# A change to a kernel

A Trainium2 kernel in Tile. Each change is traced through the code before it is run; then its result is given, and at the end why.

## The inputs

From the reference program:

~~~python
D_MODEL = 1024
BATCH = 1
SEQ = 256
DEPTH = 1
ATT_HEADS = 8
ATT_HEAD_DIM = 128
ATT_WIDTH = ATT_HEADS * ATT_HEAD_DIM
MOBA_BLOCK = 256
MOBA_TOPK = 3
Q_CHUNK = 128
ROPE_THETA = 500000.0
ROPE_DIM = ATT_HEAD_DIM // 4
GDN_HEADS = 8
GDN_KDIM = 128
GDN_VDIM = 128
GDN_KWIDTH = GDN_HEADS * GDN_KDIM
GDN_VWIDTH = GDN_HEADS * GDN_VDIM
CONV_WIDTH = 4
GDN_CHUNK = 64
EPS = 1e-6
NEG = -1e30
IN_SPLITS = [ATT_WIDTH, ATT_WIDTH, ATT_WIDTH, ATT_WIDTH,
             GDN_KWIDTH, GDN_KWIDTH, GDN_VWIDTH, GDN_VWIDTH,
             GDN_HEADS, GDN_HEADS,
             D_MODEL, D_MODEL]
IN_COLS = int(sum(IN_SPLITS))
IN_OFFSETS = [int(o) for o in np.cumsum(IN_SPLITS)[:-1]]
kernel_name = "moba_gdn_gated_hybrid_block"
_drawn_inputs = setup_inputs
def setup_inputs(seed: int = 0) -> dict:
    key = jax.random.key(seed)
    ks = jax.random.split(key, 12)
    conv_ch = 2 * GDN_KWIDTH + GDN_VWIDTH
    x = jax.random.normal(ks[0], (BATCH, SEQ, D_MODEL), jnp.float32)
    pre_norm_w = 1.0 + 0.05 * jax.random.normal(ks[1], (DEPTH, D_MODEL), jnp.float32)
    w_in = jax.random.normal(ks[2], (DEPTH, D_MODEL, IN_COLS), jnp.float32) * D_MODEL ** -0.5
    conv_w = jax.random.normal(ks[3], (DEPTH, CONV_WIDTH, conv_ch), jnp.float32) * CONV_WIDTH ** -0.5
    a_log = jnp.log(jax.random.uniform(ks[4], (DEPTH, GDN_HEADS), jnp.float32, 1.0, 16.0))
    dt = jnp.exp(jax.random.uniform(ks[5], (DEPTH, GDN_HEADS), jnp.float32,
                                    float(np.log(1e-3)), float(np.log(1e-1))))
    dt_bias = dt + jnp.log(-jnp.expm1(-dt))
    gdn_norm_w = 1.0 + 0.05 * jax.random.normal(ks[6], (DEPTH, GDN_VDIM), jnp.float32)
    w_branch_a = jax.random.normal(ks[7], (DEPTH, ATT_WIDTH, D_MODEL), jnp.float32) * ATT_WIDTH ** -0.5
    w_branch_b = jax.random.normal(ks[8], (DEPTH, GDN_VWIDTH, D_MODEL), jnp.float32) * GDN_VWIDTH ** -0.5
    w_out = jax.random.normal(ks[9], (DEPTH, D_MODEL, D_MODEL), jnp.float32) * D_MODEL ** -0.5
    post_norm_w = 1.0 + 0.05 * jax.random.normal(ks[10], (DEPTH, D_MODEL), jnp.float32)
    return {"x": x, "pre_norm_w": pre_norm_w, "w_in": w_in, "conv_w": conv_w,
            "a_log": a_log, "dt_bias": dt_bias, "gdn_norm_w": gdn_norm_w,
            "w_branch_a": w_branch_a, "w_branch_b": w_branch_b, "w_out": w_out,
            "post_norm_w": post_norm_w}
def setup_inputs(seed=0):
    import zlib
    import numpy as np
    out = dict(_drawn_inputs(seed))
    spreads = {}
    factors = {}
    for name, (base, spread) in spreads.items():
        noise = np.random.default_rng([zlib.crc32(name.encode()), seed]).standard_normal(out[name].shape)
        drawn = base * np.exp(spread * noise) if base else spread * noise
        out[name] = __import__('jax').numpy.asarray(drawn.astype(out[name].dtype))
    for name, factor in factors.items():
        out[name] = (out[name] * factor).astype(out[name].dtype)
    return out
~~~

## The kernel

This version passes the check below.

~~~python
from contextlib import ExitStack
import numpy as np
import concourse.bass as bass
import concourse.tile as tile
from concourse import mybir
from concourse._compat import with_exitstack
F32 = mybir.dt.float32
F32R = mybir.dt.float32r
I32 = mybir.dt.int32
AF = mybir.ActivationFunctionType
OP = mybir.AluOpType
P = 128
S = 256
D = 1024
H = 8
KT = D // P
NT = S // P
CW = 256
EPS = 1e-6
NEG = -1.0e30
ROPE_THETA = 500000.0
HALF = 16
QA, KA, VA, ZA, QB, KB, VB, ZB = [1024 * i for i in range(8)]
BD = 8192
GA = 8208
GB = 9232
@with_exitstack
def tile_moba_gdn_block(
    ctx: ExitStack,
    tc: tile.TileContext,
    x: bass.AP,
    pre_w: bass.AP,
    w_in: bass.AP,
    conv_w: bass.AP,
    a_log: bass.AP,
    dt_bias: bass.AP,
    gdn_w: bass.AP,
    w_a: bass.AP,
    w_b: bass.AP,
    w_out: bass.AP,
    post_w: bass.AP,
    c_sq: bass.AP,
    c_rope: bass.AP,
    out: bass.AP,
):
    nc = tc.nc
    clk = {"V": 0.0, "A": 0.0, "G": 0.0, "T": 0.0, "D": 0.0}
    cur = [0.0]
    frompe = [False]
    def run(e, cost, lat=0.16):
        s = max(clk[e], 0.0 if e == "T" and frompe[0] else cur[0])
        clk[e] = s + cost
        cur[0] = clk[e] + lat
        frompe[0] = e == "T"
    def at(t):
        cur[0] = t
        frompe[0] = False
    def size(ap):
        n = 1
        for d in ap.shape[1:]:
            n *= d
        return n
    def cost_v(op, n):
        if op in ("tensor_copy", "tensor_scalar"):
            return 0.13 + n / 1500.0
        if op == "reciprocal":
            return 0.07 + n * 0.0065
        return (0.13 if op == "scalar_tensor_tensor" else 0.07) + n / 960.0
    def cost_a(op, n):
        return 0.15 + n / 1200.0
    def cost_g(op, n):
        return 0.12 + n / 470.0 if op != "memset" else 0.1 + n / 1000.0
    class Eng:
        def __init__(self, e, eng, cost):
            self.e, self.eng, self.cost = e, eng, cost
        def __getattr__(self, op):
            fn = getattr(self.eng, op)
            def call(out, *a, **k):
                run(self.e, self.cost(op, size(out)))
                return fn(out, *a, **k)
            return call
    V = Eng("V", nc.vector, cost_v)
    A = Eng("A", nc.scalar, cost_a)
    G = Eng("G", nc.gpsimd, cost_g)
    class PE:
        def matmul(self, out, l, r, **k):
            one = l.dtype == F32R
            run("T", max(0.107, size(out) / 2350.0) if one else max(0.215, size(out) / 590.0), 0.25)
            nc.tensor.matmul(out, l, r, **k)
        def transpose(self, out, i, d):
            run("T", 0.11, 0.25)
            nc.tensor.transpose(out, i, d)
    T = PE()
    def dma(q, dst, src, after=False):
        if q is nc.gpsimd:
            run("G", 1.05, 0.0)
        s = max(clk["D"], cur[0])
        n = size(dst) * 4 * dst.shape[0]
        clk["D"] = s + n / 330000.0
        cur[0] = clk["D"] + 2.4
        q.dma_start(dst, src)
    cst = ctx.enter_context(tc.tile_pool(name="cst", bufs=1))
    big = ctx.enter_context(tc.tile_pool(name="big", bufs=9))
    dp = ctx.enter_context(tc.tile_pool(name="dp", bufs=24))
    wp = ctx.enter_context(tc.tile_pool(name="wp", bufs=4))
    tmp = ctx.enter_context(tc.tile_pool(name="tmp", bufs=2))
    psP = ctx.enter_context(tc.tile_pool(name="psP", bufs=3, space=bass.MemoryType.PSUM))
    psM = ctx.enter_context(tc.tile_pool(name="psM", bufs=5, space=bass.MemoryType.PSUM))
    dr = ctx.enter_context(tc.tile_pool(name="dr", bufs=1, space=bass.MemoryType.DRAM))
    ctx.enter_context(tc.manual_schedule())
    def bigt(name, dt=F32):
        return big.tile([P, 2048], dt, tag="big", name=name)
    def dt_(name, dt=F32):
        return dp.tile([P, 2, 256], dt, tag="d", name=name)
    def f(ap):
        return ap.bitcast(F32)
    def act(o, i, fn, **kw):
        A.activation(o, i, fn, **kw)
    tasks = []
    banks = [5]
    def tick():
        keep = cur[0], frompe[0]
        for e in list(tasks):
            if e[0] <= clk["T"]:
                step(e)
        cur[0], frompe[0] = keep
    def step(e):
        at(e[0])
        try:
            d = next(e[1])
            e[0] = clk["T"] + d if d else cur[0]
        except StopIteration:
            tasks.remove(e)
    def spawn(gen, first=True):
        keep = cur[0], frompe[0]
        e = [cur[0], gen]
        tasks.append(e)
        if first:
            step(e)
        cur[0], frompe[0] = keep
    def take(name):
        while banks[0] == 0:
            yield 0.3
        banks[0] -= 1
        return psM.tile([P, 512], F32, tag="m", name=name)
    def give():
        banks[0] += 1
    def until(cond):
        while not cond():
            yield 0.3
    flags = {}
    def done(k):
        flags[k] = cur[0]
    def need(*ks):
        while not all(k in flags for k in ks):
            yield 0.3
        t = max(flags[k] for k in ks)
        at(max(t, cur[0]))
        while clk["T"] < t:
            yield
    def drain(*ks):
        n = 0
        while not all(k in flags for k in ks):
            tick()
            clk["T"] += 0.2
            n += 1
            assert n < 5000, "stuck"
    xf = x.rearrange("b (t p) d -> p (b t) d", p=P)
    x0 = bigt("x0").rearrange("p (t d) -> p t d", t=NT)
    for t in range(NT):
        dma(nc.sync, x0[:, t, :], xf[:, t, :])
    sq = cst.tile([P, 768], F32, name="sq")
    dma(nc.scalar, sq[:, 0:128], c_sq[:, 0:128])
    par = cst.tile([P, 128], F32, name="par")
    G.memset(par, 0.0)
    dma(nc.scalar, par[97:105, :], pre_w.rearrange("o (k p) -> (o k) p", p=P))
    dma(nc.scalar, par[0:96, :], conv_w.rearrange("o w (b c) -> (o w b) c", c=P))
    dma(nc.scalar, par[96:97, :], gdn_w)
    dma(nc.gpsimd, sq[:, 128:768], c_sq[:, 128:768])
    ident = sq[:, 0:128]
    tri = sq[:, 128:256]
    mkl = sq[:, 256:384]
    mku = sq[:, 384:512]
    amask = sq[:, 512:768]
    rbd = cst.tile([P, KT, 16], F32, name="rbd")
    dma(nc.gpsimd, rbd, w_in.rearrange("(k p) c -> p k c", p=P)[:, :, BD:BD + 16])
    dtb = cst.tile([P, 2, 8], F32, name="dtb")
    dma(nc.gpsimd, dtb[:, 0, :], dt_bias.to_broadcast([P, H]))
    dma(nc.gpsimd, dtb[:, 1, :], a_log.to_broadcast([P, H]))
    ones = cst.tile([P, 2], F32, name="ones")
    G.memset(ones, 1.0)
    slots = []
    def add(kind, i, src, c0):
        slots.append((kind, i, src, c0))
    def pair(kind, o, n, src=w_in):
        for j in range(2):
            add(kind, 2 * n + j, src, o + (2 * n + j) * P)
    for n in range(4):
        pair("kb", KB, n)
        pair("qb", QB, n)
        pair("va", VA, n)
    for n in range(4):
        pair("qa", QA, n)
        pair("vb", VB, n)
        pair("zb", ZB, n)
    for k, o in (("ka", KA), ("za", ZA), ("ga", GA), ("gb", GB)):
        for n in range(4):
            pair(k, o, n)
    for n in range(8):
        add("wa", n, w_a, n * P)
        add("wb", n, w_b, n * P)
    for n in range(4):
        pair("wo", 0, n, w_out)
    NS = len(slots)
    LA = 3
    raws, wts, natw = {}, {}, {}
    def load(i):
        if i < NS:
            kind, n, src, c0 = slots[i]
            r = wp.tile([P, KT, P], F32, tag="raw", bufs=5, name=f"raw{i}")
            at(clk["T"])
            dma(nc.sync, r, src.rearrange("(k p) c -> p k c", p=P)[:, :, c0:c0 + P])
            raws[i] = r
            done(f"raw{i}")
    def prep(i):
        kind, n, src, c0 = slots[i]
        yield from need(f"raw{i}")
        r = raws.pop(i)
        if kind in ("va", "wo"):
            if n % 2 == 0:
                natw[kind, n // 2] = [bigt(f"{kind}{w}{n}", F32R).rearrange("p (k c) -> p k c", k=KT) for w in "hl"]
            c = slice((n % 2) * P, (n % 2) * P + P)
            hi, lo = (a[:, :, c] for a in natw[kind, n // 2])
        else:
            hi = wp.tile([P, KT, P], F32R, tag="hi", name=f"hi{i}")
            lo = wp.tile([P, KT, P], F32R, tag="lo", name=f"lo{i}")
            wts[i] = (hi, lo)
        act(hi, r, AF.Copy)
        yield
        if i < 48 and i % 3 == 2:
            G.tensor_tensor(lo, r, f(hi), op=OP.subtract)
        else:
            V.tensor_sub(lo, r, f(hi))
        done(f"w{i}")
        load(i + 5)
    def projT(i, rh, rl, name):
        hi, lo = wts.pop(i)
        ps = psP.tile([P, S], F32, tag="pj", name=name)
        c = 0
        for k in range(KT):
            for a, b in ((hi, rh), (hi, rl), (lo, rh)):
                T.matmul(ps, a[:, k, :], b(k), start=(c == 0), stop=(c == 3 * KT - 1))
                c += 1
                if c % 3 == 0 and c < 24:
                    tick()
        return ps
    def projN(lh, ll, t, wh, wl, name):
        ps = psP.tile([P, S], F32, tag="pj", name=name)
        c = 0
        for k in range(KT):
            for a, b in ((lh, wh), (ll, wh), (lh, wl)):
                T.matmul(ps, a(k)[:, t * P:(t + 1) * P], b[:, k, :], start=(c == 0), stop=(c == 3 * KT - 1))
                c += 1
                if c % 3 == 0 and c < 24:
                    tick()
        return ps
    def rsqrt(dst, src, n, name):
        a = tmp.tile([P, 2, 16], F32, tag="rsq", name=name)
        y, u = a[:, 0, :n], a[:, 1, :n]
        V.tensor_scalar(y.bitcast(I32), src.bitcast(I32), -0.5, float(0x5F3759DF), op0=OP.mult, op1=OP.add)
        for it in range(3):
            V.scalar_tensor_tensor(u, y, -0.5, y, op0=OP.mult, op1=OP.mult)
            V.tensor_mul(u, u, src)
            V.scalar_tensor_tensor(dst if it == 2 else y, u, 1.5, y, op0=OP.add, op1=OP.mult)
    for i in range(5):
        load(i)
    ss = cst.tile([P, 8], F32, name="ss")
    hn = bigt("hn").rearrange("p (t d) -> p t d", t=NT)
    act(hn[:, 0, :], x0[:, 0, :], AF.Square, accum_out=ss[:, 0:1])
    V.scalar_tensor_tensor(hn[:, 1, :], x0[:, 1, :], 1.0, x0[:, 1, :], op0=OP.mult, op1=OP.mult,
                           accum_out=ss[:, 1:2])
    V.tensor_scalar(ss[:, 2:4], ss[:, 0:2], 1.0 / D, EPS, op0=OP.mult, op1=OP.add)
    rsqrt(ss[:, 4:6], ss[:, 2:4], 2, "rx")
    banks[0] -= 1
    ps = psM.tile([P, 512], F32, tag="m", name="parT")
    T.transpose(ps[:, 0:128], par, ident)
    parT = cst.tile([P, 105], F32, name="parT")
    V.tensor_copy(parT, ps[:, 0:105])
    give()
    cw = parT[:, 0:96].rearrange("p (w b) -> p w b", w=4)
    gdnw = parT[:, 96:97]
    Hh = bigt("Hh", F32R).rearrange("p (k s) -> p k s", k=KT)
    Hl = bigt("Hl", F32R).rearrange("p (k s) -> p k s", k=KT)
    hh, hl = (lambda k: Hh[:, k, :]), (lambda k: Hl[:, k, :])
    for cq in range(4):
        c = slice(cq * 256, (cq + 1) * 256)
        V.tensor_scalar(hn[:, 0, c], x0[:, 0, c], ss[:, 4:5], None, op0=OP.mult)
        act(hn[:, 1, c], x0[:, 1, c], AF.Copy, scale=ss[:, 5:6])
        ps = psM.tile([P, 512], F32, tag="m", name=f"hT{cq}").rearrange("p (k s) -> p k s", k=2)
        for kk in range(2):
            for t in range(NT):
                k = cq * 2 + kk
                T.transpose(ps[:, kk, t * P:(t + 1) * P], hn[:, t, k * P:(k + 1) * P], ident)
        for kk in range(2):
            k = cq * 2 + kk
            pw_ = parT[:, 97 + k:98 + k]
            act(Hh[:, k, :], ps[:, kk, :], AF.Copy, scale=pw_)
            V.scalar_tensor_tensor(Hl[:, k, :], ps[:, kk, :], pw_, f(Hh[:, k, :]), op0=OP.mult, op1=OP.subtract)
    for i in range(LA):
        spawn(prep(i))
    sm = cst.tile([P, 20, 16], F32, name="sm")
    def sv(i):
        return sm[:, i, :].rearrange("p (t h) -> p t h", t=NT)
    (BETA, GG, GN, EG, EGL, K2, Q2, RK, RKB, CC, CE, T0, T1, T2, T3, F_, SSO, NCE) = range(18)
    Grow = bigt("Grow").rearrange("p (u s) -> p u s", u=16)
    def betadecay():
        hbd = cst.tile([P, KT, 16], F32R, name="hbd")
        lbd = cst.tile([P, KT, 16], F32R, name="lbd")
        act(hbd, rbd, AF.Copy)
        V.tensor_sub(lbd, rbd, f(hbd))
        yield
        psb = yield from take("psbd")
        i = 0
        for k in range(KT):
            for a, b in ((hbd, Hh), (hbd, Hl), (lbd, Hh)):
                T.matmul(psb[0:16, 0:S], a[:, k, :], b[:, k, :], start=(i == 0), stop=(i == 3 * KT - 1))
                i += 1
        bdT = cst.tile([16, S], F32, name="bdT")
        V.tensor_copy(bdT, psb[0:16, 0:S])
        yield
        for t in range(NT):
            T.transpose(psb[:, 256 + t * 16:256 + (t + 1) * 16], bdT[:, t * P:(t + 1) * P], ident[0:16, 0:16])
        bd = cst.tile([P, NT, 16], F32, name="bd")
        V.tensor_copy(bd, psb[:, 256:288])
        yield
        act(sv(BETA), bd[:, :, 0:8], AF.Exp, scale=-1.0)
        ea = cst.tile([P, 1, 8], F32, name="ea")
        act(ea[:, 0, :], dtb[:, 1, :], AF.Exp)
        V.tensor_tensor(sv(T0), bd[:, :, 8:16], dtb[:, 0:1, :].to_broadcast([P, NT, 8]), op=OP.add)
        V.tensor_scalar(sv(T1), sv(T0), 0.0, -1.0, op0=OP.max, op1=OP.mult)
        V.tensor_scalar(sv(T2), sv(T0), 0.0, None, op0=OP.min)
        V.tensor_tensor(sv(T2), sv(T2), sv(T1), op=OP.add)
        act(sv(T2), sv(T2), AF.Exp)
        yield
        V.tensor_scalar(sv(BETA), sv(BETA), 1.0, None, op0=OP.add)
        V.reciprocal(sv(BETA), sv(BETA))
        V.tensor_scalar(sv(T3), sv(T2), 2.0, None, op0=OP.add)
        V.reciprocal(sv(T0), sv(T3))
        V.tensor_mul(sv(T2), sv(T2), sv(T0))
        V.tensor_mul(sv(T3), sv(T2), sv(T2))
        V.tensor_scalar(sv(T0), sv(T3), 1.0 / 15.0, None, op0=OP.mult)
        for c in (13, 11, 9, 7, 5, 3):
            V.scalar_tensor_tensor(sv(T0), sv(T0), 1.0 / c, sv(T3), op0=OP.add, op1=OP.mult)
        V.scalar_tensor_tensor(sv(T0), sv(T0), 1.0, sv(T2), op0=OP.add, op1=OP.mult)
        V.scalar_tensor_tensor(sv(T1), sv(T0), -2.0, sv(T1), op0=OP.mult, op1=OP.add)
        V.tensor_tensor(sv(GG), sv(T1), ea.to_broadcast([P, NT, 8]), op=OP.mult)
        yield
        for t in range(NT):
            T.matmul(psb[:, 300 + t * 8:308 + t * 8], tri, sv(GG)[:, t, :], start=True, stop=True)
        V.tensor_copy(sm[:, GN, :], psb[:, 300:316])
        yield
        T.transpose(psb[0:16, 320:448], sm[:, GN, :], ident)
        gT = cst.tile([16, P], F32, name="gT")
        V.tensor_copy(gT, psb[0:16, 320:448])
        give()
        dg = dr.tile([16, P], F32, name="dg")
        dma(nc.gpsimd, dg, gT)
        dma(nc.gpsimd, Grow.rearrange("p u s -> p (u s)"),
                            dg.rearrange("u s -> (u s)").rearrange("(o n) -> o n", o=1).to_broadcast([P, 2048]))
        done("grow")
        act(sm[:, EG, :], sm[:, GN, :], AF.Exp)
        yield
        V.tensor_tensor(sm[:, EGL, :], Grow[:, :, 127], sm[:, GN, :], op=OP.subtract)
        yield
        act(sm[:, EGL, :], sm[:, EGL, :], AF.Exp)
    kq = [dt_(f"kq{h}").rearrange("p a (b s) -> p a b s", b=2) for h in range(H)]
    AV = [None] * H
    va = bigt("va").rearrange("p (t d) -> p t d", t=NT)
    Mall = bigt("Mall").rearrange("p (u s) -> p u s", u=16)
    Mv = Mall.rearrange("p (t h) s -> p t h s", t=NT)
    Gv = Grow.rearrange("p (t h) s -> p t h s", t=NT)
    def conv(ps, blk, dst, name, then=None):
        acc = tmp.tile([P, S], F32, tag="w1", bufs=10, name=f"acc{name}")
        th = tmp.tile([P, S], F32, tag="w1", bufs=10, name=f"th{name}")
        act(acc, ps, AF.Copy, scale=cw[:, 3, blk:blk + 1])
        for w in (2, 1, 0):
            sh = 3 - w
            V.scalar_tensor_tensor(acc[:, sh:], ps[:, :S - sh], cw[:, w, blk:blk + 1], acc[:, sh:],
                                   op0=OP.mult, op1=OP.add)
        yield
        act(th, acc, AF.Tanh, scale=0.5)
        yield
        V.scalar_tensor_tensor(dst, th.rearrange("p (t s) -> p t s", t=NT), 1.0,
                               acc.rearrange("p (t s) -> p t s", t=NT), op0=OP.add, op1=OP.mult)
        done(name)
        if then is not None:
            yield from then
    psq = psM.tile([P, 512], F32, tag="m", name="psq")
    def unit(h):
        yield from need("grow", f"k{h}", f"q{h}")
        us = slice(h, 16, 8)
        sqt = tmp.tile([P, 2, P], F32, tag="w1", bufs=10, name=f"sqt{h}")
        G.tensor_tensor(sqt, kq[h][:, :, 1, :], kq[h][:, :, 1, :], op=OP.mult)
        e = tmp.tile([P, 3, 2, P], F32, tag="E", bufs=2, name=f"E{h}")
        gb = sm[:, GN, us].unsqueeze(2).to_broadcast([P, 2, P])
        G.tensor_tensor(e[:, 2], Grow[:, us, :], gb, op=OP.subtract)
        G.tensor_tensor(e[:, 0:2], e[:, 2].unsqueeze(1).to_broadcast([P, 2, 2, P]),
                        sq[:, 256:512].rearrange("p (m s) -> p m s", m=2).unsqueeze(2).to_broadcast([P, 2, 2, P]),
                        op=OP.add)
        yield
        ps_ = yield from take(f"kk{h}")
        ps = ps_.rearrange("p (t s) -> p t s", t=NT)
        for t in range(NT):
            T.matmul(ps[:, t, :], kq[h][:, t, 0, :], kq[h][:, t, :, :], start=True, stop=True)
        yield
        AV[h] = dt_(f"AV{h}").rearrange("p a (t s) -> p a t s", t=NT)
        for t in range(NT):
            u = t * 8 + h
            V.scalar_tensor_tensor(Mall[:, u, :], ps[:, t, 0:128], 1.0, ident, op0=OP.mult, op1=OP.mult,
                                   accum_out=sm[:, K2, u:u + 1])
            T.matmul(psq[:, 2 * u:2 * u + 2], sqt[:, t, :], ones, start=True, stop=True)
        act(e[:, 0], e[:, 0], AF.Exp, scale=-1.0)
        act(e[:, 1], e[:, 1], AF.Exp)
        yield
        V.tensor_tensor(Mall[:, us, :], ps[:, :, 0:128], e[:, 0], op=OP.mult)
        V.tensor_tensor(AV[h][:, 0], ps[:, :, 128:256], e[:, 1], op=OP.mult)
        give()
        eg = tmp.tile([P, P], F32, tag="w1", bufs=10, name=f"eg{h}")
        act(eg, Grow[:, 8 + h, :], AF.Exp)
        G.tensor_tensor(kq[h][:, 1, 1, :], kq[h][:, 1, 1, :], eg, op=OP.mult)
        done(f"unit{h}")
    DT = [None]
    def inverses():
        yield from need(*[f"unit{h}" for h in range(H)])
        V.tensor_scalar(sm[:, T0, :], sm[:, K2, :], 4.0 * EPS, None, op0=OP.add)
        rsqrt(sm[:, RK, :], sm[:, T0, :], 16, "rk")
        V.tensor_mul(sm[:, RKB, :], sm[:, RK, :], sm[:, BETA, :])
        V.tensor_mul(sm[:, CC, :], sm[:, RK, :], sm[:, RKB, :])
        V.scalar_tensor_tensor(sm[:, NCE, :], sm[:, CC, :], -1.0, sm[:, EG, :], op0=OP.mult, op1=OP.mult)
        V.tensor_scalar(sm[:, RKB, :], sm[:, RKB, :], 0.5, None, op0=OP.mult)
        done("rkb")
        V.tensor_scalar(sm[:, Q2, :], psq[:, 0:32].rearrange("p (u o) -> p u o", o=2)[:, :, 0], EPS * 128.0,
                        EPS * 128.0 * 4.0 * EPS, op0=OP.mult, op1=OP.add)
        give()
        for u in range(16):
            V.tensor_scalar(Mall[:, u, :], Mall[:, u, :], sm[:, CC, u:u + 1], None, op0=OP.mult)
        dN = dr.tile([4, 16, 32, 32], F32, name="dN")
        for b in range(4):
            dma(nc.gpsimd, dN[b].rearrange("u i j -> i u j"), Mall[32 * b:32 * b + 32, :, 32 * b:32 * b + 32])
        NT_ = bigt("NtTt")
        Nt = NT_[:, 0:1024].rearrange("p (i j) -> p i j", i=32)
        Tt = NT_[:, 1024:1536].rearrange("p (c i) -> p c i", c=16)
        op = NT_[:, 1536:2048].rearrange("p (c i) -> p c i", c=16)
        dma(nc.gpsimd, Tt.rearrange("p c i -> p (c i)"), c_rope[:, 512:1024])
        for hf in range(2):
            dma(nc.gpsimd, Nt[64 * hf:64 * hf + 64].rearrange("p i j -> p (i j)"),
                                dN.rearrange("b u i j -> (b u) (i j)"))
        for b in range(4):
            G.memset(Mall[32 * b:32 * b + 32, :, 32 * b:32 * b + 32], 0.0)
        DT[0] = bigt("DT").rearrange("p (u s) -> p u s", u=16)
        G.memset(DT[0], 0.0)
        yield
        for j in range(31):
            n = 31 - j
            V.tensor_tensor(op[:, :, :n], Tt[:, :, j:j + 1].to_broadcast([P, 16, n]),
                            Nt[:, j + 1:32, j].unsqueeze(1).to_broadcast([P, 16, n]), op=OP.mult)
            V.tensor_tensor(Tt[:, :, j + 1:32], Tt[:, :, j + 1:32], op[:, :, :n], op=OP.subtract)
            yield
        dT = dr.tile([2, 4, 16, 16, 32], F32, name="dT")
        dma(nc.gpsimd, dT.rearrange("f b u c i -> (f b u) (c i)"), Tt.rearrange("p c i -> p (c i)"))
        for b in range(4):
            for hf in range(2):
                dma(nc.gpsimd, DT[0][32 * b + 16 * hf:32 * b + 16 * hf + 16, :, 32 * b:32 * b + 32],
                                    dT[hf, b].rearrange("u c i -> c u i"))
        yield
        done("dt")
    def vnat(h, v2):
        yield
        ps = yield from take(f"vT{h}")
        for t in range(NT):
            T.transpose(ps[:, t * P:(t + 1) * P], v2[:, t, :], ident)
        yield from need("rkb")
        yield
        for t in range(NT):
            u = t * 8 + h
            act(AV[h][:, 1, t, :], ps[:, t * P:(t + 1) * P], AF.Copy, scale=sm[:, RKB, u:u + 1])
        give()
        done(f"vs{h}")
    zs = [None] * H
    def zgate(dst, ps, name):
        th = tmp.tile([P, S], F32, tag="w1", bufs=10, name=f"thz{name}")
        act(th, ps, AF.Tanh, scale=0.5)
        yield
        V.scalar_tensor_tensor(dst, th, 1.0, ps, op0=OP.add, op1=OP.mult)
        done(f"z{name}")
    running = [0]
    def head(h):
        yield from need("dt", f"vs{h}")
        yield from until(lambda: running[0] < 3)
        running[0] += 1
        u0, u1 = h, 8 + h
        us = slice(h, 16, 8)
        Vs = AV[h][:, 1]
        AT = AV[h][:, 0]
        ps = yield from take(f"dl{h}")
        for t in range(NT):
            T.matmul(ps[:, t * P:(t + 1) * P], Mall[:, t * 8 + h, :], DT[0][:, t * 8 + h, :], start=True, stop=True)
        T.transpose(ps[:, 256:384], kq[h][:, 0, 0, :], ident)
        T.matmul(ps[:, 384:512], DT[0][:, u0, :], Vs[:, 0, :], start=True, stop=True)
        act(Mall[:, us, :], ps[:, 0:256].rearrange("p (t s) -> p t s", t=NT), AF.Copy)
        xz = tmp.tile([P, P], F32, tag="xz", bufs=4, name=f"xz{h}a")
        V.tensor_copy(xz, ps[:, 384:512])
        kd = tmp.tile([P, P], F32, tag="kd", bufs=3, name=f"kd{h}")
        act(kd, ps[:, 256:384], AF.Copy, scale=sm[:, EGL, u0:u0 + 1])
        yield
        def iters(u, xz, nm):
            xc = xz
            for it in range(3):
                T.matmul(ps[:, P * it:P * it + P], Mall[:, u, :], xc, start=True, stop=True)
                xn = tmp.tile([P, P], F32, tag="xn", bufs=6, name=f"xn{h}{nm}{it}")
                V.tensor_tensor(xn, xz, ps[:, P * it:P * it + P], op=OP.subtract)
                xc = xn
                yield
            return xc
        vn0 = yield from iters(u0, xz, "a")
        T.matmul(ps[:, 384:512], kd, vn0, start=True, stop=True)
        S1 = tmp.tile([P, P], F32, tag="S1", bufs=3, name=f"S1{h}")
        act(S1, ps[:, 384:512], AF.Copy)
        T.matmul(ps[:, 0:128], AT[:, 0, :], vn0, start=True, stop=True)
        jk = tmp.tile([P, P], F32, tag="w1", bufs=10, name=f"jk{h}")
        act(Vs[:, 0, :], ps[:, 0:128], AF.Copy)
        yield
        T.matmul(ps[:, 128:256], kq[h][:, 1, 0, :], S1, start=True, stop=True)
        V.scalar_tensor_tensor(Vs[:, 1, :], ps[:, 128:256], sm[:, NCE, u1:u1 + 1], Vs[:, 1, :],
                               op0=OP.mult, op1=OP.add)
        act(jk, Vs[:, 0, :], AF.Square, accum_out=sm[:, SSO, u0:u0 + 1])
        yield
        T.matmul(ps[:, 384:512], DT[0][:, u1, :], Vs[:, 1, :], start=True, stop=True)
        xz = tmp.tile([P, P], F32, tag="xz", bufs=4, name=f"xz{h}b")
        V.tensor_copy(xz, ps[:, 384:512])
        yield
        vn1 = yield from iters(u1, xz, "b")
        T.matmul(ps[:, 384:512], kq[h][:, 1, 1, :], S1, start=True, stop=False)
        T.matmul(ps[:, 384:512], AT[:, 1, :], vn1, start=False, stop=True)
        act(Vs[:, 1, :], ps[:, 384:512], AF.Copy)
        give()
        running[0] -= 1
        yield
        act(jk, Vs[:, 1, :], AF.Square, accum_out=sm[:, SSO, u1:u1 + 1])
        done(f"o{h}")
    yb = [None] * H
    ya = [None] * H
    def hilo(y, src):
        act(y[:, 0, :], src, AF.Copy)
        G.tensor_tensor(y[:, 1, :], src, f(y[:, 0, :]), op=OP.subtract)
    def ybtask():
        yield from need(*[f"o{h}" for h in range(H)])
        V.scalar_tensor_tensor(sm[:, T0, :], sm[:, SSO, :], 1.0 / 128.0, sm[:, Q2, :], op0=OP.mult, op1=OP.add)
        rsqrt(sm[:, F_, :], sm[:, T0, :], 16, "rf")
        V.tensor_scalar(sm[:, F_, :], sm[:, F_, :], 0.5, None, op0=OP.mult)
        yield
        for h in range(H):
            ps = yield from take(f"oT{h}")
            Vs = AV[h][:, 1]
            for t in range(NT):
                u = t * 8 + h
                V.tensor_scalar(Vs[:, t, :], Vs[:, t, :], sm[:, F_, u:u + 1], None, op0=OP.mult)
            yield
            for t in range(NT):
                T.transpose(ps[:, t * P:(t + 1) * P], Vs[:, t, :], ident)
            y = tmp.tile([P, S], F32, tag="w1", bufs=10, name=f"yb_{h}")
            V.scalar_tensor_tensor(y, ps[:, 0:S], gdnw, zs[h][:, 0, :], op0=OP.mult, op1=OP.mult)
            give()
            yb[h] = dt_(f"yb{h}", F32R)
            hilo(yb[h], y)
            yield
        done("yb")
    qa = [None]
    ka = [None]
    def ropetask():
        yield from need(*[f"qa{h}" for h in range(H)], *[f"ka{h}" for h in range(H)])
        rope = cst.tile([P, 2, S], F32, name="rope")
        dma(nc.gpsimd, rope.rearrange("p a s -> p (a s)"), c_rope[:, 0:512])
        dq = dr.tile([2, 8, 32, S], F32, name="dq")
        dq2 = dr.tile([2, 8, 32, S], F32, name="dq2")
        rt_ = bigt("rt").rearrange("p (i w s) -> p i w s", i=4, w=2)
        rt = [rt_[:, i] for i in range(4)]
        for w, a in enumerate((qa[0], ka[0])):
            dma(nc.gpsimd, dq[w].rearrange("h r s -> r h s"), a[0:32, :, :])
        for w in range(2):
            for a in range(2):
                dma(nc.gpsimd, rt[a][:, w, :], dq[w, :, 16 * a:16 * a + 16, :])
        yield
        cosb = rope[:, 0:1, :].to_broadcast([P, 2, S])
        sinb = rope[:, 1:2, :].to_broadcast([P, 2, S])
        G.tensor_tensor(rt[2], rt[0], cosb, op=OP.mult)
        G.tensor_tensor(rt[3], rt[1], sinb, op=OP.mult)
        G.tensor_tensor(rt[2], rt[2], rt[3], op=OP.subtract)
        G.tensor_tensor(rt[3], rt[0], sinb, op=OP.mult)
        G.tensor_tensor(rt[0], rt[1], cosb, op=OP.mult)
        G.tensor_tensor(rt[3], rt[3], rt[0], op=OP.add)
        for w in range(2):
            for a in range(2):
                dma(nc.gpsimd, dq2[w, :, 16 * a:16 * a + 16, :], rt[2 + a][:, w, :])
        for w, a in enumerate((qa[0], ka[0])):
            dma(nc.gpsimd, a[0:32, :, :], dq2[w].rearrange("h r s -> r h s"))
        yield
        done("rope")
    SC = 128.0 ** -0.5
    arun = [0]
    def att(h):
        yield from need("rope", f"za{h}")
        yield from until(lambda: arun[0] < 2)
        arun[0] += 1
        q, k = qa[0][:, h, :], ka[0][:, h, :]
        ps = yield from take(f"s{h}")
        T.matmul(ps[:, 0:128], q[:, 0:128], k[:, 0:128], start=True, stop=True)
        T.matmul(ps[:, 128:384], q[:, 128:256], k, start=True, stop=True)
        pp = tmp.tile([P, 768], F32, tag="E", bufs=2, name=f"p{h}")
        p = pp[:, 0:384]
        mx = tmp.tile([P, 8], F32, tag="mx", name=f"mx{h}")
        ab = ((0, 128), (128, 384))
        for t, (a, b) in enumerate(ab):
            V.tensor_tensor_reduce(p[:, a:b], ps[:, a:b], amask[:, 256 - (b - a):256], 1.0, NEG, op0=OP.add, op1=OP.max,
                                   accum_out=mx[:, t:t + 1])
        V.tensor_scalar(mx[:, 2:4], mx[:, 0:2], -SC, None, op0=OP.mult)
        yield
        for t, (a, b) in enumerate(ab):
            act(p[:, a:b], p[:, a:b], AF.Exp, scale=SC, bias=mx[:, 2 + t:3 + t], accum_out=mx[:, 4 + t:5 + t])
        yield
        V.reciprocal(mx[:, 6:8], mx[:, 4:6])
        for t, (a, b) in enumerate(ab):
            V.tensor_scalar(p[:, a:b], p[:, a:b], mx[:, 6 + t:7 + t], None, op0=OP.mult)
        yield
        for i in range(3):
            T.transpose(ps[:, i * P:(i + 1) * P], p[:, i * P:(i + 1) * P], ident)
        pe = pp[:, 384:768]
        act(pe, ps[:, 0:384], AF.Copy)
        yield
        hs = slice(h * P, (h + 1) * P)
        T.matmul(ps[:, 0:256], va[:, 0, hs], pe[:, 0:256], start=True, stop=False)
        T.matmul(ps[:, 128:256], va[:, 1, hs], pe[:, 256:384], start=False, stop=True)
        y = tmp.tile([P, S], F32, tag="w1", bufs=10, name=f"ya_{h}")
        V.scalar_tensor_tensor(y, ps[:, 0:256], 0.5, zs[h][:, 1, :], op0=OP.mult, op1=OP.mult)
        give()
        ya[h] = dt_(f"ya{h}", F32R)
        hilo(ya[h], y)
        arun[0] -= 1
        done(f"ya{h}")
    tg = [None] * KT
    mt = {}
    mHL = [None, None]
    def merge(n, pa, pb):
        m, y = pa, pb
        yield
    def outn(n, t, ps):
        yield
    spawn(betadecay())
    for h in range(H):
        spawn(unit(h), False)
    spawn(inverses(), False)
    for h in range(H):
        spawn(head(h), False)
    spawn(ybtask(), False)
    spawn(ropetask(), False)
    for h in range(H):
        spawn(att(h), False)
    xr = pwt = None
    ob = None
    fo = cst.tile([P, 2, 16], F32, name="fo")
    of = out.rearrange("b (t p) d -> p (b t) d", p=P)
    def final(t, n, ps):
        c = slice(n * 256, n * 256 + 256)
        jk = tmp.tile([P, S], F32, tag="w1", bufs=10, name=f"jo{t}{n}")
        act(jk, ps, AF.Square, accum_out=fo[:, t, n:n + 1])
        V.tensor_tensor(ob[:, t, c], ps, pwt[:, c], op=OP.mult)
        if n == 3:
            V.tensor_reduce(fo[:, t, 4:5], fo[:, t, 0:4], axis=mybir.AxisListType.X, op=OP.add)
            V.tensor_scalar(fo[:, t, 5:6], fo[:, t, 4:5], 1.0 / D, 4.0 * EPS, op0=OP.mult, op1=OP.add)
            rsqrt(fo[:, t, 6:7], fo[:, t, 5:6], 1, f"ro{t}")
            for q in range(2):
                c = slice(q * 512, q * 512 + 512)
                V.scalar_tensor_tensor(ob[:, t, c], ob[:, t, c], fo[:, t, 6:7], xr[:, t, c], op0=OP.mult, op1=OP.add)
                dma(nc.sync if q == 0 else nc.scalar, of[:, t, c], ob[:, t, c])
    for i, (kind, n, src, c0) in enumerate(slots):
        if i + LA < NS:
            spawn(prep(i + LA))
        drain(f"w{i}")
        at(flags[f"w{i}"])
        if kind == "wa" and n == 0:
            drain("yb", *[f"ya{h}" for h in range(H)])
        if kind in ("kb", "qb", "vb"):
            ps = projT(i, hh, hl, f"p{kind}{n}")
            if kind == "kb":
                spawn(conv(ps, 8 + n, kq[n][:, :, 0, :], f"k{n}"))
            elif kind == "qb":
                spawn(conv(ps, n, kq[n][:, :, 1, :], f"q{n}"))
            else:
                v2 = tmp.tile([P, NT, P], F32, tag="w1", bufs=10, name=f"v2{n}")
                spawn(conv(ps, 16 + n, v2, f"v{n}", vnat(n, v2)))
        elif kind in ("zb", "za"):
            w = 0 if kind == "zb" else 1
            ps = projT(i, hh, hl, f"p{kind}{n}")
            if w == 0:
                zs[n] = dt_(f"zs{n}")
            spawn(zgate(zs[n][:, w, :], ps, kind[1] + str(n)))
        elif kind in ("qa", "ka"):
            dst = qa if kind == "qa" else ka
            if n == 0:
                dst[0] = bigt(kind).rearrange("p (k s) -> p k s", k=KT)
            ps = projT(i, hh, hl, f"p{kind}{n}")
            act(dst[0][:, n, :], ps, AF.Copy)
            done(f"{kind}{n}")
        elif kind == "va":
            if n % 2 == 1:
                wh, wl = natw.pop((kind, n // 2))
                for t in range(NT):
                    ps = projN(hh, hl, t, wh, wl, f"pva{n}{t}")
                    act(va[:, t, (n // 2) * 256:(n // 2) * 256 + 256], ps, AF.Copy)
                    if t == 0:
                        tick()
        elif kind in ("ga", "gb"):
            w = 0 if kind == "ga" else 1
            if w == 0:
                tg[n] = dt_(f"tg{n}")
            ps = projT(i, hh, hl, f"p{kind}{n}")
            act(tg[n][:, w, :], ps, AF.Tanh, scale=0.5)
        elif kind == "wa":
            ps = projT(i, lambda k: ya[k][:, 0, :], lambda k: ya[k][:, 1, :], f"pwa{n}")
            m = tmp.tile([P, S], F32, tag="w1", bufs=10, name=f"m{n}")
            V.scalar_tensor_tensor(m, tg[n][:, 0, :], 1.0, ps, op0=OP.add, op1=OP.mult)
        elif kind == "wb":
            ps = projT(i, lambda k: yb[k][:, 0, :], lambda k: yb[k][:, 1, :], f"pwb{n}")
            y = tmp.tile([P, S], F32, tag="w1", bufs=10, name=f"my{n}")
            V.scalar_tensor_tensor(y, tg[n][:, 1, :], 1.0, ps, op0=OP.add, op1=OP.mult)
            G.tensor_tensor(y, y, m, op=OP.add)
            if n == 0:
                mH = bigt("mH", F32R).rearrange("p (k s) -> p k s", k=KT)
                mL = bigt("mL", F32R).rearrange("p (k s) -> p k s", k=KT)
                xr = bigt("xr").rearrange("p (t d) -> p t d", t=NT)
                dma(nc.gpsimd, xr, xf)
                pwt = bigt("pwt")[:, 0:D]
                dma(nc.gpsimd, pwt, post_w.to_broadcast([P, D]))
            act(mH[:, n, :], y, AF.Copy)
            V.tensor_sub(mL[:, n, :], y, f(mH[:, n, :]))
        elif kind == "wo":
            mh, ml = (lambda k: mH[:, k, :]), (lambda k: mL[:, k, :])
            if n == 1:
                ob = bigt("ob").rearrange("p (t d) -> p t d", t=NT)
            todo = {1: [(0, 0), (1, 0)], 3: [(0, 1), (1, 1)], 5: [], 7: [(0, 2), (0, 3), (1, 2), (1, 3)]}.get(n, [])
            for t, c in todo:
                wh, wl = natw["wo", c]
                ps = projN(mh, ml, t, wh, wl, f"po{t}{c}")
                final(t, c, ps)
                tick()
        tick()
_INS = ["x", "pre_norm_w", "w_in", "conv_w", "a_log", "dt_bias", "gdn_norm_w", "w_branch_a", "w_branch_b", "w_out",
        "post_norm_w"]
_FLAT = {"w_in": (D, 10256), "w_branch_a": (D, D), "w_branch_b": (D, D), "w_out": (D, D)}
_OUTS = [((1, S, D), "float32")]
def _constants():
    i = np.arange(P)
    sq = np.zeros((P, 896), np.float32)
    sq[:, 0:128] = np.eye(P)
    sq[:, 128:256] = i[:, None] <= i[None, :]
    sq[:, 256:384] = np.where(i[:, None] > i[None, :], 0.0, 1e30)
    sq[:, 384:512] = np.where(i[:, None] <= i[None, :], 0.0, -1e30)
    sq[:, 640:768] = np.where(i[:, None] >= i[None, :], 0.0, NEG)
    rope = np.zeros((P, 1024), np.float32)
    inv = np.power(np.float32(ROPE_THETA), -np.arange(HALF, dtype=np.float32) * np.float32(2.0 / 32))
    ang = np.arange(S, dtype=np.float32)[None, :] * inv.astype(np.float32)[i % HALF][:, None]
    rope[:, 0:256] = np.cos(ang)
    rope[:, 256:512] = np.sin(ang)
    tt = np.zeros((P, 16, 32), np.float32)
    for p in range(P):
        for c in range(16):
            tt[p, c, 16 * (p // 64) + c] = 1.0
    rope[:, 512:1024] = tt.reshape(P, 512)
    return {"c_sq": sq, "c_rope": rope}
def kernel(**inputs):
    import concourse.bacc as _bacc
    from concourse.bass_utils import run_bass_kernel_spmd as _run
    nc = _bacc.Bacc("TRN2", target_bir_lowering=False, num_devices=1)
    arrays, args = {}, []
    vals = {}
    for name in _INS:
        a = np.ascontiguousarray(inputs[name])
        if name in _FLAT:
            a = a.reshape(_FLAT[name])
        vals[name] = a
    vals.update(_constants())
    for name, a in vals.items():
        arrays[f"in_{name}_dram"] = a
        args.append(nc.dram_tensor(f"in_{name}_dram", a.shape, mybir.dt.from_np(a.dtype), kind="ExternalInput").ap())
    for i, (shape, dtype) in enumerate(_OUTS):
        dt = mybir.dt.from_np(np.dtype(dtype))
        args.append(nc.dram_tensor(f"out_{i}_dram", shape, dt, kind="ExternalOutput").ap())
    with tile.TileContext(nc) as tc:
        tile_moba_gdn_block(tc, *args)
    r = _run(nc, [arrays], core_ids=[0])
    return r.results[0]["out_0_dram"]
~~~

## The check

Each version is built for the chip and then run in the instruction-level simulator with its race detector on. The run must end, and the outputs must be finite and agree with the reference within bounds. A version can fail by a data race, a semaphore race, a deadlock, NaN or inf, wrong values, a read of memory that it has not written, or a refusal by the build. The simulator fills memory that was never written with NaN and refuses most reads of bytes that still belong to an earlier tile. Tile gives a tile its slot at its first write; tiles of one tag take their slots in the order in which the code first writes them, while other ready work may be reordered; a deadlock over slots is found when the kernel is built.

## Change 1, to the kernel above

~~~diff
--- before.py
+++ after.py
@@ -47,14 +47,17 @@
     clk = {"V": 0.0, "A": 0.0, "G": 0.0, "T": 0.0, "D": 0.0}
     cur = [0.0]
     frompe = [False]
+    dbase = [None]
     def run(e, cost, lat=0.16):
         s = max(clk[e], 0.0 if e == "T" and frompe[0] else cur[0])
         clk[e] = s + cost
         cur[0] = clk[e] + lat
         frompe[0] = e == "T"
+        dbase[0] = None
     def at(t):
         cur[0] = t
         frompe[0] = False
+        dbase[0] = None
     def size(ap):
         n = 1
         for d in ap.shape[1:]:
@@ -91,13 +94,16 @@
             run("T", 0.11, 0.25)
             nc.tensor.transpose(out, i, d)
     T = PE()
-    def dma(q, dst, src, after=False):
+    def dma(q, dst, src):
+        base = cur[0] if dbase[0] is None else dbase[0]
         if q is nc.gpsimd:
-            run("G", 1.05, 0.0)
-        s = max(clk["D"], cur[0])
-        n = size(dst) * 4 * dst.shape[0]
-        clk["D"] = s + n / 330000.0
-        cur[0] = clk["D"] + 2.4
+            clk["G"] = max(clk["G"], base) + 1.05
+        n = size(dst) * 4 * dst.shape[0] / 330000.0
+        clk["D"] = max(clk["D"], clk["T"])
+        end = max(clk["D"], base) + n
+        clk["D"] += n
+        at(max(end + 2.4, cur[0]))
+        dbase[0] = base
         q.dma_start(dst, src)
     cst = ctx.enter_context(tc.tile_pool(name="cst", bufs=1))
     big = ctx.enter_context(tc.tile_pool(name="big", bufs=9))
@@ -111,6 +117,7 @@
     def bigt(name, dt=F32):
         return big.tile([P, 2048], dt, tag="big", name=name)
     def dt_(name, dt=F32):
+        slots_d[0] -= 1
         return dp.tile([P, 2, 256], dt, tag="d", name=name)
     def f(ap):
         return ap.bitcast(F32)
@@ -118,6 +125,10 @@
         A.activation(o, i, fn, **kw)
     tasks = []
     banks = [5]
+    slots_d = [24]
+    def room():
+        while slots_d[0] < 1:
+            yield 0.3
     def tick():
         keep = cur[0], frompe[0]
         for e in list(tasks):
@@ -167,16 +178,15 @@
             assert n < 5000, "stuck"
     xf = x.rearrange("b (t p) d -> p (b t) d", p=P)
     x0 = bigt("x0").rearrange("p (t d) -> p t d", t=NT)
-    for t in range(NT):
-        dma(nc.sync, x0[:, t, :], xf[:, t, :])
+    dma(nc.sync, x0[:, 0, :], xf[:, 0, :])
+    dma(nc.sync, x0[:, 1, :], xf[:, 1, :])
     sq = cst.tile([P, 768], F32, name="sq")
-    dma(nc.scalar, sq[:, 0:128], c_sq[:, 0:128])
+    dma(nc.sync, sq[:, 0:128], c_sq[:, 0:128])
     par = cst.tile([P, 128], F32, name="par")
     G.memset(par, 0.0)
-    dma(nc.scalar, par[97:105, :], pre_w.rearrange("o (k p) -> (o k) p", p=P))
-    dma(nc.scalar, par[0:96, :], conv_w.rearrange("o w (b c) -> (o w b) c", c=P))
-    dma(nc.scalar, par[96:97, :], gdn_w)
-    dma(nc.gpsimd, sq[:, 128:768], c_sq[:, 128:768])
+    dma(nc.sync, par[97:105, :], pre_w.rearrange("o (k p) -> (o k) p", p=P))
+    dma(nc.gpsimd, par[0:96, :], conv_w.rearrange("o w (b c) -> (o w b) c", c=P))
+    dma(nc.gpsimd, par[96:97, :], gdn_w)
     ident = sq[:, 0:128]
     tri = sq[:, 128:256]
     mkl = sq[:, 256:384]
@@ -187,6 +197,7 @@
     dtb = cst.tile([P, 2, 8], F32, name="dtb")
     dma(nc.gpsimd, dtb[:, 0, :], dt_bias.to_broadcast([P, H]))
     dma(nc.gpsimd, dtb[:, 1, :], a_log.to_broadcast([P, H]))
+    dma(nc.gpsimd, sq[:, 128:768], c_sq[:, 128:768])
     ones = cst.tile([P, 2], F32, name="ones")
     G.memset(ones, 1.0)
     slots = []
@@ -272,21 +283,35 @@
             V.scalar_tensor_tensor(u, y, -0.5, y, op0=OP.mult, op1=OP.mult)
             V.tensor_mul(u, u, src)
             V.scalar_tensor_tensor(dst if it == 2 else y, u, 1.5, y, op0=OP.add, op1=OP.mult)
+    def rsqrt1(jobs, name):
+        t = [tmp.tile([P, 4], F32, tag=f"rs{i}", name=f"{name}{i}") for i in range(len(jobs))]
+        for a, (d, s_, sc, ad) in zip(t, jobs):
+            V.tensor_scalar(a[:, 0:1], s_, sc, ad, op0=OP.mult, op1=OP.add)
+        for a in t:
+            V.tensor_scalar(a[:, 1:2].bitcast(I32), a[:, 0:1].bitcast(I32), -0.5, float(0x5F3759DF), op0=OP.mult,
+                            op1=OP.add)
+        for a in t:
+            V.tensor_scalar(a[:, 0:1], a[:, 0:1], -0.5, None, op0=OP.mult)
+        for it in range(3):
+            for a in t:
+                V.scalar_tensor_tensor(a[:, 2:3], a[:, 1:2], a[:, 0:1], a[:, 1:2], op0=OP.mult, op1=OP.mult)
+            for a, (d, *_) in zip(t, jobs):
+                V.scalar_tensor_tensor(d if it == 2 else a[:, 1:2], a[:, 2:3], 1.5, a[:, 1:2], op0=OP.add,
+                                       op1=OP.mult)
     for i in range(5):
         load(i)
-    ss = cst.tile([P, 8], F32, name="ss")
+    ss = [cst.tile([P, 4], F32, name=f"ss{t}") for t in range(NT)]
     hn = bigt("hn").rearrange("p (t d) -> p t d", t=NT)
-    act(hn[:, 0, :], x0[:, 0, :], AF.Square, accum_out=ss[:, 0:1])
+    at(4.0)
+    act(hn[:, 0, :], x0[:, 0, :], AF.Square, accum_out=ss[0][:, 0:1])
+    at(6.0)
     V.scalar_tensor_tensor(hn[:, 1, :], x0[:, 1, :], 1.0, x0[:, 1, :], op0=OP.mult, op1=OP.mult,
-                           accum_out=ss[:, 1:2])
-    V.tensor_scalar(ss[:, 2:4], ss[:, 0:2], 1.0 / D, EPS, op0=OP.mult, op1=OP.add)
-    rsqrt(ss[:, 4:6], ss[:, 2:4], 2, "rx")
-    banks[0] -= 1
+                           accum_out=ss[1][:, 0:1])
+    rsqrt1([(s_[:, 1:2], s_[:, 0:1], 1.0 / D, EPS) for s_ in ss], "rx")
     ps = psM.tile([P, 512], F32, tag="m", name="parT")
     T.transpose(ps[:, 0:128], par, ident)
     parT = cst.tile([P, 105], F32, name="parT")
     V.tensor_copy(parT, ps[:, 0:105])
-    give()
     cw = parT[:, 0:96].rearrange("p (w b) -> p w b", w=4)
     gdnw = parT[:, 96:97]
     Hh = bigt("Hh", F32R).rearrange("p (k s) -> p k s", k=KT)
@@ -294,20 +319,20 @@
     hh, hl = (lambda k: Hh[:, k, :]), (lambda k: Hl[:, k, :])
     for cq in range(4):
         c = slice(cq * 256, (cq + 1) * 256)
-        V.tensor_scalar(hn[:, 0, c], x0[:, 0, c], ss[:, 4:5], None, op0=OP.mult)
-        act(hn[:, 1, c], x0[:, 1, c], AF.Copy, scale=ss[:, 5:6])
-        ps = psM.tile([P, 512], F32, tag="m", name=f"hT{cq}").rearrange("p (k s) -> p k s", k=2)
-        for kk in range(2):
-            for t in range(NT):
-                k = cq * 2 + kk
-                T.transpose(ps[:, kk, t * P:(t + 1) * P], hn[:, t, k * P:(k + 1) * P], ident)
-        for kk in range(2):
-            k = cq * 2 + kk
-            pw_ = parT[:, 97 + k:98 + k]
-            act(Hh[:, k, :], ps[:, kk, :], AF.Copy, scale=pw_)
-            V.scalar_tensor_tensor(Hl[:, k, :], ps[:, kk, :], pw_, f(Hh[:, k, :]), op0=OP.mult, op1=OP.subtract)
-    for i in range(LA):
-        spawn(prep(i))
+        V.tensor_scalar(hn[:, 0, c], x0[:, 0, c], ss[0][:, 1:2], None, op0=OP.mult)
+        act(hn[:, 1, c], x0[:, 1, c], AF.Copy, scale=ss[1][:, 1:2])
+    for k in range(KT):
+        if k % 2 == 0:
+            ps = psM.tile([P, 512], F32, tag="m", name=f"hT{k}")
+        else:
+            ps = psP.tile([P, S], F32, tag="pj", name=f"hT{k}")
+        for t in range(NT):
+            T.transpose(ps[:, t * P:(t + 1) * P], hn[:, t, k * P:(k + 1) * P], ident)
+        pw_ = parT[:, 97 + k:98 + k]
+        act(Hh[:, k, :], ps[:, 0:S], AF.Copy, scale=pw_)
+        V.scalar_tensor_tensor(Hl[:, k, :], ps[:, 0:S], pw_, f(Hh[:, k, :]), op0=OP.mult, op1=OP.subtract)
+        if k in (3, 5, 7):
+            spawn(prep(k // 2 - 1))
     sm = cst.tile([P, 20, 16], F32, name="sm")
     def sv(i):
         return sm[:, i, :].rearrange("p (t h) -> p t h", t=NT)
@@ -344,15 +369,22 @@
         yield
         V.tensor_scalar(sv(BETA), sv(BETA), 1.0, None, op0=OP.add)
         V.reciprocal(sv(BETA), sv(BETA))
+        yield
         V.tensor_scalar(sv(T3), sv(T2), 2.0, None, op0=OP.add)
         V.reciprocal(sv(T0), sv(T3))
+        yield
         V.tensor_mul(sv(T2), sv(T2), sv(T0))
+        yield
         V.tensor_mul(sv(T3), sv(T2), sv(T2))
+        yield
         V.tensor_scalar(sv(T0), sv(T3), 1.0 / 15.0, None, op0=OP.mult)
         for c in (13, 11, 9, 7, 5, 3):
             V.scalar_tensor_tensor(sv(T0), sv(T0), 1.0 / c, sv(T3), op0=OP.add, op1=OP.mult)
+            yield
         V.scalar_tensor_tensor(sv(T0), sv(T0), 1.0, sv(T2), op0=OP.add, op1=OP.mult)
+        yield
         V.scalar_tensor_tensor(sv(T1), sv(T0), -2.0, sv(T1), op0=OP.mult, op1=OP.add)
+        yield
         V.tensor_tensor(sv(GG), sv(T1), ea.to_broadcast([P, NT, 8]), op=OP.mult)
         yield
         for t in range(NT):
@@ -465,7 +497,8 @@
             V.tensor_tensor(op[:, :, :n], Tt[:, :, j:j + 1].to_broadcast([P, 16, n]),
                             Nt[:, j + 1:32, j].unsqueeze(1).to_broadcast([P, 16, n]), op=OP.mult)
             V.tensor_tensor(Tt[:, :, j + 1:32], Tt[:, :, j + 1:32], op[:, :, :n], op=OP.subtract)
-            yield
+            if j < 4 or j % 2 == 0:
+                yield
         dT = dr.tile([2, 4, 16, 16, 32], F32, name="dT")
         dma(nc.gpsimd, dT.rearrange("f b u c i -> (f b u) (c i)"), Tt.rearrange("p c i -> p (c i)"))
         for b in range(4):
@@ -487,6 +520,7 @@
         give()
         done(f"vs{h}")
     zs = [None] * H
+    zsuse = [0] * H
     def zgate(dst, ps, name):
         th = tmp.tile([P, S], F32, tag="w1", bufs=10, name=f"thz{name}")
         act(th, ps, AF.Tanh, scale=0.5)
@@ -544,6 +578,7 @@
         T.matmul(ps[:, 384:512], AT[:, 1, :], vn1, start=False, stop=True)
         act(Vs[:, 1, :], ps[:, 384:512], AF.Copy)
         give()
+        slots_d[0] += 1
         running[0] -= 1
         yield
         act(jk, Vs[:, 1, :], AF.Square, accum_out=sm[:, SSO, u1:u1 + 1])
@@ -571,6 +606,9 @@
             y = tmp.tile([P, S], F32, tag="w1", bufs=10, name=f"yb_{h}")
             V.scalar_tensor_tensor(y, ps[:, 0:S], gdnw, zs[h][:, 0, :], op0=OP.mult, op1=OP.mult)
             give()
+            zsuse[h] += 1
+            slots_d[0] += 1 + (zsuse[h] == 2)
+            yield from room()
             yb[h] = dt_(f"yb{h}", F32R)
             hilo(yb[h], y)
             yield
@@ -643,6 +681,9 @@
         y = tmp.tile([P, S], F32, tag="w1", bufs=10, name=f"ya_{h}")
         V.scalar_tensor_tensor(y, ps[:, 0:256], 0.5, zs[h][:, 1, :], op0=OP.mult, op1=OP.mult)
         give()
+        zsuse[h] += 1
+        slots_d[0] += zsuse[h] == 2
+        yield from room()
         ya[h] = dt_(f"ya{h}", F32R)
         hilo(ya[h], y)
         arun[0] -= 1
@@ -676,8 +717,7 @@
         V.tensor_tensor(ob[:, t, c], ps, pwt[:, c], op=OP.mult)
         if n == 3:
             V.tensor_reduce(fo[:, t, 4:5], fo[:, t, 0:4], axis=mybir.AxisListType.X, op=OP.add)
-            V.tensor_scalar(fo[:, t, 5:6], fo[:, t, 4:5], 1.0 / D, 4.0 * EPS, op0=OP.mult, op1=OP.add)
-            rsqrt(fo[:, t, 6:7], fo[:, t, 5:6], 1, f"ro{t}")
+            rsqrt1([(fo[:, t, 6:7], fo[:, t, 4:5], 1.0 / D, 4.0 * EPS)], f"ro{t}")
             for q in range(2):
                 c = slice(q * 512, q * 512 + 512)
                 V.scalar_tensor_tensor(ob[:, t, c], ob[:, t, c], fo[:, t, 6:7], xr[:, t, c], op0=OP.mult, op1=OP.add)
@@ -722,6 +762,11 @@
         elif kind in ("ga", "gb"):
             w = 0 if kind == "ga" else 1
             if w == 0:
+                for _ in range(5000):
+                    if slots_d[0] > 0:
+                        break
+                    tick()
+                    clk["T"] += 0.2
                 tg[n] = dt_(f"tg{n}")
             ps = projT(i, hh, hl, f"p{kind}{n}")
             act(tg[n][:, w, :], ps, AF.Tanh, scale=0.5)
~~~

### Trace

1. Hunks in order.
   - `run`, `at`, `dma`: host-side clock model gets `dbase`; the `after` argument goes. This alters only when generators step, hence emission order.
   - `dt_`, `slots_d = [24]`, `room()`: a counter for tag "d" (24 slots).
   - Initial loads: `sq`, `par` pieces change queue and order.
   - `rsqrt1`: new tags "rs0", "rs1", [P,4] F32, default 2 buffers.
   - `ss` becomes two [P,4] tiles; the `banks` decrement and `give()` around `parT` both go.
   - The hT loop: one bank per k, alternating psM and psP; `prep` spawned at k = 3, 5, 7.
   - `betadecay`: more yields. `inverses`: fewer yields.
   - `head`, `ybtask`, `att`, `ga`: `slots_d` and `zsuse` updates and waits.
   - `final`: `rsqrt1` replaces `rsqrt`.

2. Names. Is `slots_d` bound before `dt_` runs? The first call is `kq = [dt_(...)]`, after `slots_d = [24]`. `zsuse` is made before any head or att task is stepped. No remaining call passes `after=`. `dbase` is mutated by index, so no scope error.

3. Initial loads. `G.memset(par, 0.0)` covers all 128 rows; three DMAs then write rows 97:105, 0:96 and 96. They are disjoint, and Tile orders each after the memset and before `T.transpose(ps[:, 0:128], par, ident)`. `ident` is `sq[:, 0:128]`, loaded on sync; columns 128:768 arrive from the gpsimd queue before `tri`, the masks or `amask` are read, by Tile's dependency. Nothing unwritten is read.

4. `rsqrt1`. For x = s·sc+ad: column 0 = x, column 1 = the bit estimate from -0.5·bits + 0x5F3759DF, then column 0 = -x/2. Each trip: column 2 = (y·(-x/2))·y, then y = (column 2 + 1.5)·y. That is Newton's step, the same algebra as `rsqrt`. The magic line precedes the halving, so it reads x itself. On the third trip it writes `d`: `ss[t][:, 1:2]`, or `fo[:, t, 6:7]`. Column 3 is never read. Consumers read `ss[0][:, 1:2]` and `ss[1][:, 1:2]`. Values agree. Operands are SBUF [P,1] fp32, legal on the Vector engine.

5. hT loop. k=0: psM, two transposes into columns 0:128 and 128:256; k=1: psP [P,256]; k=7: psP. Does the second transpose's flag destroy the first's data? The Trainium skill (PSUM) says clearing touches status bits, not data, so `ps[:, 0:S]` holds both. Reads follow at once, so psM holds at most `parT` plus four hT tiles = 5 and psP 4 tiles over 3 slots, each released by reads emitted before the next allocation of need. `k // 2 - 1` gives 0, 1, 2 at k = 3, 5, 7: three preps, equal to LA. Closed.

6. `banks`. Before: 5-1+1 = 5. After: 5. `psq` is still uncounted until `inverses` calls `give()`, leaving 6 counted for 5 real. Can six be held? Heads hold at most 3 (`running`), att at most 2 (`arun`), and `ybtask` needs every `o{h}`, so it holds one only when no head does. Vnats precede att, since rope needs `ka7` at slot 55 or so while vb ends before 48. The maximum is 5. Before `rkb`, `psq` leaves four for units and vnats; the units stay staggered because each puts about 2.6 of G cost ahead of its `take`, and the first vb is slot 26, after q7 at slot 21. This rests on the timing model.

7. Does the changed timing break anything else? Emission order is a topological order of data dependences, so a faster or slower model cannot by itself form a cycle; only slot waits whose release is emitted later can. `grow` loses one 2.4 and one 1.05 because both DMAs share `base`, and the added yields cost at most a tick (about 0.33) each, some 4. The two roughly offset. About two to four units then become ready together. Tag "E" has 2 buffers, so a third unit's write on G waits for unit 0's exp and products. Those are emitted about 5 later, while a `lo` on G queued behind the wait is used three slots (about 7.9) later. The margin is modest, but no cycle is shown.

8. DRAM round trips: `dg`, `dN`, `dT`, `dq`, `dq2` are still written then read as pool tiles. The model now treats consecutive DMAs as parallel, but that is bookkeeping; Tile's semaphore still orders the read. The Trainium skill (DMA) says one queue does not order dependent DMAs, and the completion semaphore is what does; no hunk removes one.

9. `slots_d`. kq takes 8 (16 left), AV 8 (8 left), zs 8 (0 left). Heads start after `dt`, hence after every unit, so yb comes after AV; kq, AV and zs together make 24, so AV finds space as long as no tg or ya is taken before it. Each head adds 1 after its last kq read, `T.matmul(ps[:, 384:512], kq[h][:, 1, 1, :], S1...)`, which is emitted. `ybtask` adds 1 for AV after the transposes, the last AV reads, then takes 1: `room()` never blocks there. zs is credited only on the second use, whichever side comes second.

10. Can tg and ya starve? With all heads done, a early ya tiles, t tg tiles and all yb done: free = 8 - a + a - t = 8 - t, positive for t < 8. Afterwards each remaining att credits its own zs before taking. Final: 8 yb + 8 ya + 8 tg = 24. The `ga` loop ticks up to 5000 times while yb, which needs nothing from tg, proceeds. The reservation precedes `projT`, so ticks inside it cannot overcommit. Closed.

11. An att paused in `room()` holds `y` of tag "w1". It has already called `give()`, and its E tile's last read is emitted. Live w1 then: 2 such y, up to 3 `jk`, a gate `th` or two, one yb y: below 10. Closed.

12. Space, padded to 32 bytes per tile. big 73728, dp 49152, raw 20480, hi+lo 32768, w1 10240, E 6144, rsq 256, xz 2048, kd 1536, xn 3072, S1 1536, mx 64: 201024. cst before 10848, total 211872. The change adds 32 (`ss`) and 128 (rs0, rs1): 212032. The Trainium skill (SBUF) gives about 208 KiB = 212992. It fits with less than 1,000 to spare.

13. Big pool: allocations are unchanged. At the wo phase, mH, mL, xr, pwt and two weight pairs make 8; the next pair's hi takes the ninth, and its lo and `ob` wait on wo pair 0, whose T reads depend on nothing blocked on V (psP has 3 banks). This closes under either prep timing.

14. Weighing. No wrong value, unwritten read or illegal operand was found, and the new counters balance. The riskiest new access is `ya[h] = dt_(...)`, closed by `yield from room()` after the zs credit. What remains is a slot deadlock from shifted emission (steps 6 and 7), then the thin SBUF margin. The forecast is a pass.

Verdict before the run: it passes the check (chance of passing: 79 in 100).

### Result

The version passed the check.

## Why change 1 passed

A near version deadlocked:

~~~text
DeadlockException: Deadlock detected!
Tile raw78_3680 (needed by I-3681, InstDMACopy from kernel.py::107) is waiting for a slot of tag 'raw' of pool 'wp' (bufs=5); all of that tag's slots are held by raw73_3435, raw74_3533, raw75_3572, raw76_3600, raw77_3643.
Tile tg5_3605 (needed by I-3651, InstActivation from kernel.py::83) is waiting for a slot of tag 'd' of pool 'dp' (bufs=24); all of that tag's slots are held by AV4_1034, AV5_1089, AV6_1293, AV7_1343, tg0_3365, tg1_3408, tg2_3463, tg3_3499, tg4_3560, ya0_3113, ya1_3150, ya2_3246, ya3_3253, ya4_3423, ya5_3543, ya6_3617, yb0_3444, yb1_3529, yb2_3627, zs3_1814, zs4_2011, zs5_2055, zs6_2251, zs7_2295.
[cut]
~~~

From that version to this one (the hunks that bear on the fault; 6 others are left out):

~~~diff
--- before.py
+++ after.py
@@ -118,4 +118,5 @@
         return big.tile([P, 2048], dt, tag="big", name=name)
     def dt_(name, dt=F32):
+        slots_d[0] -= 1
         return dp.tile([P, 2, 256], dt, tag="d", name=name)
     def f(ap):
@@ -125,4 +126,8 @@
     tasks = []
     banks = [5]
+    slots_d = [24]
+    def room():
+        while slots_d[0] < 1:
+            yield 0.3
     def tick():
         keep = cur[0], frompe[0]
@@ -494,4 +521,5 @@
         done(f"vs{h}")
     zs = [None] * H
+    zsuse = [0] * H
     def zgate(dst, ps, name):
         th = tmp.tile([P, S], F32, tag="w1", bufs=10, name=f"thz{name}")
@@ -551,4 +579,5 @@
         act(Vs[:, 1, :], ps[:, 384:512], AF.Copy)
         give()
+        slots_d[0] += 1
         running[0] -= 1
         yield
@@ -578,4 +607,7 @@
             V.scalar_tensor_tensor(y, ps[:, 0:S], gdnw, zs[h][:, 0, :], op0=OP.mult, op1=OP.mult)
             give()
+            zsuse[h] += 1
+            slots_d[0] += 1 + (zsuse[h] == 2)
+            yield from room()
             yb[h] = dt_(f"yb{h}", F32R)
             hilo(yb[h], y)
@@ -650,4 +682,7 @@
         V.scalar_tensor_tensor(y, ps[:, 0:256], 0.5, zs[h][:, 1, :], op0=OP.mult, op1=OP.mult)
         give()
+        zsuse[h] += 1
+        slots_d[0] += zsuse[h] == 2
+        yield from room()
         ya[h] = dt_(f"ya{h}", F32R)
         hilo(ya[h], y)
@@ -729,4 +763,9 @@
             w = 0 if kind == "ga" else 1
             if w == 0:
+                for _ in range(5000):
+                    if slots_d[0] > 0:
+                        break
+                    tick()
+                    clk["T"] += 0.2
                 tg[n] = dt_(f"tg{n}")
             ps = projT(i, hh, hl, f"p{kind}{n}")
~~~

The riskiest point is tag "d": 24 slots shared by kq, AV, zs, tg, yb and ya, while the `ga` projections run beside heads, `ybtask` and `att`.

In the near version `tg[n] = dt_(f"tg{n}")` was emitted with nothing counting the slots. Its message lists 24 holders: AV4-AV7 (4), tg0-tg4 (5), ya0-ya6 (7), yb0-yb2 (3), zs3-zs7 (5). tg5's activation waits for a 25th. The AV and zs tiles are freed by `ybtask` work for the later heads, and zs7 also needs its read in `att(7)`. That work was likely held, through waits on other Scalar work, behind tg5 on the in-order Scalar queue; the message is cut before it names that link.

This version emits `tg` only after `if slots_d[0] > 0: break`, ticking the generators meanwhile. `yb` and `ya` pass `room()`. Credits come after the last read is emitted: kq in `head`, AV in `ybtask`, zs at its second use. At tg5's state the counter is not positive, so the loop would tick on.

The deciding rule is stated under the check, and the message fits it: a tile takes its slot at first write, so the releasing reads must not wait behind that write. The original kernel has no counter; its emission timing protected it.

On a chip. No chip run of this version is shown, and a pass in the simulator leaves that open.

The trace in hindsight. Steps 9 and 10 decided it: the 24-slot balance and the `ga` loop are what the near version lacked.

One figure is false and one is loose. Step 7: "`grow` loses one 2.4 and one 1.05"; the new `end` leaves out `clk["G"]`, so both 1.05 charges leave `cur`: 4.5 in all. Step 6: "about 2.6 of G cost"; the three operations cost 0.665 + 0.665 + 1.209 = 2.54.

Step 6 bounds heads with att but never heads with vnats, against six counted banks and five real ones; it, like step 7, rested on the timing model. The pass settles both for this build's emission order, and step 12's fit with less than 1,000 bytes to spare.

To carry over. When a change to a host-side clock model moves the emission order under manual scheduling, count each shared tag's holders at every allocation, and check that the reads which free a slot are emitted before the write that needs it, or at least cannot wait behind it.
